# A change to a kernel

A Trainium2 kernel in Tile. Each change is traced through the code before it is run; then its result is given, and at the end why.

## The inputs

From the reference program:

~~~python
D_MODEL = 2048
BATCH = 1
SEQ = 256
DEPTH = 1
MLA_HEADS = 16
MLA_Q_RANK = 512
MLA_KV_RANK = 512
MLA_NOPE = 128
MLA_ROPE = 64
MLA_V = 128
MLA_QK_DIM = MLA_NOPE + MLA_ROPE
ROPE_THETA = 10000.0
FOX_HEADS = 16
FOX_HEAD_DIM = 128
FOX_FORGET_BIAS = 2.0
MLA_WIDTH = MLA_HEADS * MLA_V
FOX_WIDTH = FOX_HEADS * FOX_HEAD_DIM
MIX_WIDTH = MLA_WIDTH + FOX_WIDTH
Q_BLOCK = 128
PEER_HEADS = 8
PEER_QUERY_DIM = 256
PEER_HALF = PEER_QUERY_DIM // 2
PEER_N_KEYS = 128
PEER_N_EXPERTS = PEER_N_KEYS * PEER_N_KEYS
PEER_TOPK = 16
PEER_BLOCK = 128
NORM_EPS = 1e-6
IN_SPLIT_SIZES = (MLA_Q_RANK, MLA_KV_RANK, MLA_ROPE,
                  FOX_WIDTH, FOX_WIDTH, FOX_WIDTH, FOX_HEADS,
                  MLA_WIDTH, FOX_WIDTH)
IN_WIDTH = sum(IN_SPLIT_SIZES)
IN_SPLIT_POINTS = tuple(sum(IN_SPLIT_SIZES[:i + 1]) for i in range(len(IN_SPLIT_SIZES) - 1))
DEPTH_2 = 2
CHUNK = 64
LEFT_CHUNKS = 8
BAND = (LEFT_CHUNKS + 1) * CHUNK
MAX_REL = 128
N_MEM = 256
MIX_WIDTH_2 = D_MODEL
def setup_inputs(seed=0):
    out = dict(first_inputs(seed))
    for name, value in second_inputs(seed + 1).items():
        if name != "x":
            out[name + "_2"] = value
    return out
def setup_inputs(seed=0):
    import zlib
    import numpy as np
    out = dict(_drawn_inputs(seed))
    spreads = {}
    factors = {'mix_norm_g': 3.499,
     'b_gate': 6.941,
     'mla_q_latent_g': 7.222,
     'mla_kv_latent_g': 6.316,
     'mla_q_norm_g': 7.723,
     'mla_k_norm_g': 7.638,
     'fox_q_norm_g': 5.064,
     'fox_k_norm_g': 5.705,
     'mem_2': 7.218,
     'a_rel_bias_2': 8.0,
     'b_gate_w_2': 3.529,
     'b_gate_b_2': 8.0,
     'b_norm_g_2': 8.0,
     'w_mem_kv_2': 6.137}
    for name, (base, spread) in spreads.items():
        noise = np.random.default_rng([zlib.crc32(name.encode()), seed]).standard_normal(out[name].shape)
        drawn = base * np.exp(spread * noise) if base else spread * noise
        out[name] = __import__('jax').numpy.asarray(drawn.astype(out[name].dtype))
    for name, factor in factors.items():
        out[name] = (out[name] * factor).astype(out[name].dtype)
    return out
~~~

## The kernel

This version passes the check below. Parts that the changes do not touch are left out, as marked.

~~~python
import numpy as np
import concourse.bacc as _bacc
import concourse.bass as bass
import concourse.tile as tile
from concourse import bass_utils, mybir
from concourse._compat import with_exitstack
F = mybir.dt.float32
R = mybir.dt.float32r
B16 = mybir.dt.bfloat16
I32 = mybir.dt.int32
U32 = mybir.dt.uint32
AF = mybir.ActivationFunctionType
OP = mybir.AluOpType
AX = mybir.AxisListType
P = 128
D = 2048
KT = 16
# ... lines 18 to 25 left out
SPLIT_BUFS = 3
AHEAD = 2
NE = 16384
A1, B0, NB = 28, 82, 111
@with_exitstack
def tile_kernel(ctx, tc, a, o):
# ... lines 32 to 35 left out
    wp = ctx.enter_context(tc.tile_pool(name="wp", bufs=SPLIT_BUFS))
    dp = ctx.enter_context(tc.tile_pool(name="dp", bufs=1, space=bass.MemoryType.DRAM))
    ps = ctx.enter_context(tc.tile_pool(name="ps", bufs=2, space=bass.MemoryType.PSUM))
    V, S, G, PE = nc.vector, nc.scalar, nc.gpsimd, nc.tensor
    SYNC = mybir.DependencyInfo(mybir.DependencyClass.Sync, mybir.DependencyReason.DATA)
    uid = [0]
    def new(shape, dt=F, cls=None):
        n = 4 if dt != B16 else 2
        for s in shape[1:]:
            n *= s
        if cls is None:
            cls = next(c for c in SIZES if SIZES[c] >= n)
        uid[0] += 1
        return ar.tile(list(shape), dt, tag=cls, bufs=SLOTS[cls], name=f"{cls}_{uid[0]}")
    def const(shape, name, dt=F):
        return cp.tile(list(shape), dt, tag=name, name=name)
    def psum(tag, shape=(P, 512), dt=F):
# ... lines 53 to 56 left out
    def load(dst, src, q=None):
        (q or nc.sync).dma_start(dst, src)
    tasks = []
    class Task:
# ... lines 61 to 68 left out
        def finish(self):
            while not self.done:
                self.step()
    def spawn(gen):
        t = Task(gen)
        tasks.append(t)
        return t
# ... lines 76 to 80 left out
    def later(n, fn):
        def gen():
            for _ in range(n):
                yield
            fn()
        return spawn(gen())
# ... lines 87 to 90 left out
    def parts(i, kt):
        n = 1 if i == 0 else 2 if i < 4 else kt
        return [slice(k, k + n) for k in range(0, kt, n)]
    live = {"raw": [], 0: [], 1: []}
    loaded = [0]
    spare = {}
    def home(i):
        return srcs[i][3] if len(srcs[i]) > 3 else "raw"
    def load_raw(i):
        if i < len(srcs):
# ... lines 101 to 103 left out
            live[h].append(i)
            if h == "raw":
                t = wp.tile([P, kt, n], F, tag="raw", bufs=RAW_BUFS, name=f"raw{i}")
# ... lines 107 to 117 left out
    def split(i):
        if i < len(srcs):
            kt, n = srcs[i][1:3]
            live[home(i)].remove(i)
            r = raws.pop(i)
            hi = wp.tile([P, kt, n], R, tag="whi", bufs=SPLIT_BUFS, name=f"whi{i}")
            lo = wp.tile([P, kt, n], R, tag="wlo", bufs=SPLIT_BUFS, name=f"wlo{i}")
            for k in parts(i, kt):
                S.copy(hi[:, k], r[:, k])
                for j in range(k.start, k.stop) if short[0] else (k,):
                    V.tensor_sub(lo[:, j], r[:, j], hi[:, j].bitcast(F))
            splits[i] = (hi, lo)
    def nxt():
# ... lines 131 to 133 left out
        while loaded[0] < len(srcs) and len(live[home(loaded[0])]) < (RAW_BUFS if home(loaded[0]) == "raw" else 1):
# ... lines 135 to 137 left out
        return splits.pop(i)
    def job(src_list, fn):
        srcs.extend(src_list)
        jobs.append(fn)
    def run():
        for fn in jobs:
            fn()
        while tasks:
            tick()
    def mm3(out, xh, xl, wh, wl, first, last):
        PE.matmul(out, xh, wh, start=first, stop=False)
# ... lines 149 to 152 left out
    def chunk(src_list, xs, after, before=None, n=512):
        def fn():
# ... lines 155 to 159 left out
            for pi in range(np_):
                kt = src_list[pi][1]
                hi, lo = nxt()
                for k in range(kt):
                    for tt in range(2):
                        tk = slice(tt * P, tt * P + P)
                        mm3(acc[tt][:, :n], sel(xh, k0 + k)[:, tk], sel(xl, k0 + k)[:, tk], hi[:, k], lo[:, k],
# ... lines 167 to 183 left out
    def transposes(ins, evac):
        for b0 in range(0, len(ins), 2):
            nb = min(2, len(ins) - b0)
            pt = psum("bt", (P, 2, 256))
            for b in range(nb):
                for tt in range(2):
                    PE.transpose(pt[:, b, tt * P:(tt + 1) * P], ins[b0 + b][tt], ident)
            evac(b0, nb, pt[:, :nb])
    def evac_split(hi, lo, gain=None):
        def f(b0, nb, pt):
            if gain is None:
                S.copy(hi[:, b0:b0 + nb], pt)
                V.tensor_sub(lo[:, b0:b0 + nb], pt, hi[:, b0:b0 + nb].bitcast(F))
            else:
                for b in range(nb):
                    g = gain[:, b0 + b:b0 + b + 1]
                    S.activation(hi[:, b0 + b], pt[:, b], AF.Copy, scale=g)
                    V.scalar_tensor_tensor(lo[:, b0 + b], pt[:, b], g, hi[:, b0 + b].bitcast(F),
                                           op0=OP.mult, op1=OP.subtract)
        return f
    def square_sums(dst, src, scale):
        junk = new([P, src.shape[2]], cls="b512" if src.shape[2] <= 128 else "k2")
        for j in range(src.shape[1]):
            S.activation(junk, src[:, j], AF.Square, scale=scale, accum_out=dst[:, j:j + 1])
# ... lines 208 to 214 left out
        V.tensor_tensor(t, t, x, op=OP.min)
# ... lines 216 to 218 left out
        V.tensor_scalar(u, t, 1.0, None, op0=OP.add)
# ... lines 220 to 227 left out
        V.tensor_scalar(x, x, 0.0, None, op0=OP.min)
        V.tensor_sub(x, x, t)
    def causal_heads(parts, extra, bias, vt, y):
        prob, probT, rs = {}, {}, {}
        def scores(h):
# ... lines 233 to 239 left out
                              stop=extra is None and i == len(pp) - 1)
                if extra is not None:
                    extra(h, out, sc[:, 2 if q1 else 0], n)
            src = sc
            if bias is not None:
                src = new([P, 3, P], cls="k2")
                b = bias(h)
                V.tensor_tensor(src[:, 1:3], sc[:, 1:3], b, op=OP.add)
                V.tensor_tensor(src[:, 0], sc[:, 0], b[:, 1], op=OP.add)
            m = new([P, 4])
            pr = new([P, 3, P], cls="k2")
            V.tensor_reduce(m[:, 0:1], src[:, 0], axis=AX.X, op=OP.max, negate=True)
            V.tensor_reduce(m[:, 1:2], src[:, 1:3], axis=AX.XY, op=OP.max, negate=True)
            S.activation(pr[:, 0], src[:, 0], AF.Exp, bias=m[:, 0:1], accum_out=m[:, 2:3])
            S.activation(pr[:, 1:3], src[:, 1:3], AF.Exp, bias=m[:, 1:2], accum_out=m[:, 3:4])
            r = new([P, 2])
            V.reciprocal(r, m[:, 2:4])
            prob[h], rs[h] = pr, r
        def trans(h):
            pr = prob.pop(h)
            pt = psum("bt", (P, 3, P))
            for i in range(3):
                PE.transpose(pt[:, i], pr[:, i], ident)
            t = new([P, 3, P], cls="k2")
            V.tensor_copy(t, pt)
            probT[h] = t
        def values(h):
            t, r = probT.pop(h), rs.pop(h)
            py = psum("bs", (P, 2, P))
            PE.matmul(py[:, 0], t[:, 0], vt[:, 0, h], start=True, stop=True)
            PE.matmul(py[:, 1], t[:, 1], vt[:, 0, h], start=True, stop=False)
            PE.matmul(py[:, 1], t[:, 2], vt[:, 1, h], start=False, stop=True)
            for tt in range(2):
                S.activation(y[:, tt, h], py[:, tt], AF.Copy, scale=r[:, tt:tt + 1])
        for s in range(6):
            if s >= 2:
                values(s - 2)
            if 1 <= s <= 4:
                trans(s - 1)
# ... lines 279 to 290 stand in the diff
        gm = const([P, KT], "g_mix")
        V.memset(nhalf, -0.5)
        st["x"] = ([], [])
        for i in range(4):
            xr = new([P, 4, 256])
            xh, xl = new([P, 4, 256], R), new([P, 4, 256], R)
            for k in parts(i, 4):
                load(xr[:, k], a["xT"][:, 4 * i:4 * i + 4][:, k])
                if i == 0 and k.start == 0:
                    load(gm, a["g_mix"])
                    load_raw(0)
            if i:
                load_raw(i)
            for j in range(4):
                g = gm[:, 4 * i + j:4 * i + j + 1]
                S.activation(xh[:, j], xr[:, j], AF.Copy, scale=g)
                V.scalar_tensor_tensor(xl[:, j], xr[:, j], g, xh[:, j].bitcast(F), op0=OP.mult, op1=OP.subtract)
            st["x"][0].append(xh)
            st["x"][1].append(xl)
            if i < AHEAD:
                split(i)
        load_raw(4)
    def start2():
        q = nc.gpsimd
        xt = new([P, 2, D], cls="k16")
        st["xt0"] = xt
        for tt in range(2):
            load(xt[:, tt], a["x"][:, tt])
        for nm, shape in (("g_lat", [P, 8]), ("g_heads", [P, 8])):
            st[nm] = const(shape, nm)
            load(st[nm], a[nm], q)
        load(ident, a["c_ident"], q)
        tmp = new([P, 192])
        st["pos"], st["freq"] = new([P, 2], I32), tmp[:, 160:192]
        load(st["pos"], a["positions"], q)
        load(st["freq"], row(a["c_freq"], 32), q)
        for i, nm in enumerate(("q", "k")):
            st["g_rope_" + nm] = tmp[:, 64 * i:64 * i + 64]
            load(st["g_rope_" + nm], row(a["g_rope_" + nm], 64), q)
        st["b_forget"] = const([P, 16], "b_forget")
        load(st["b_forget"], row(a["b_forget"], 16), q)
        st["causal"] = new([P, P])
        load(st["causal"], a["c_causal"], q)
        st["tri"], st["ones"] = const([P, P], "tri"), const([P, P], "ones")
        load(st["tri"], a["c_tri"], q)
        spawn(start2_gen())
    def start2_gen():
        xt = st["xt0"]
        rx = const([P, 2], "rx")
        st["rx"] = rx
        ss, part = new([P, 2]), new([P, 2, 4])
        for tt in range(2):
            yield
            square_sums(part[:, tt], heads4(xt[:, tt]), 1.0)
        V.tensor_reduce(ss, part, axis=AX.X, op=OP.add)
        r = rstd(ss, 2, 1.0 / D, EPS)
        G.tensor_copy(rx, r)
        V.memset(st["ones"], 1.0)
        V.tensor_copy(identb, ident)
        V.tensor_copy(maskb, st.pop("causal"))
        gk = st["g_heads"]
        st["gq_mla"], st["gq_fox"] = const([P, 1], "gq_mla"), const([P, 1], "gq_fox")
        for nm, i, d in (("gq_mla", 0, 192.0), ("gq_fox", 2, 128.0)):
            V.tensor_mul(st[nm], gk[:, i:i + 1], gk[:, i + 1:i + 2])
            V.tensor_scalar(st[nm], st[nm], d ** -0.5, None, op0=OP.mult)
    def clear():
        for _ in range(16):
            yield
        z, last = new([P, 1024]), new([P, P])
# ... lines 360 to 371 stand in the diff
        spawn(clear())
    def rope_tables_gen():
        pf, fr = new([P, 2]), st["freq"]
        V.tensor_copy(pf, st["pos"])
        ang, k, t = new([P, 2, 32]), new([P, 2, 32]), new([P, 2, 32])
        for tt in range(2):
            V.tensor_scalar(ang[:, tt], fr, pf[:, tt:tt + 1], None, op0=OP.mult)
        yield
        magic = 12582912.0
        V.tensor_scalar(k, ang, 0.5 / PI, magic, op0=OP.mult, op1=OP.add)
        V.tensor_scalar(k, k, magic, None, op0=OP.subtract)
        rest = 2 * PI
        for bits in (7, 11, 15, None):
            c = rest if bits is None else np.floor(rest * 2.0 ** bits) / 2.0 ** bits
            rest -= c
            V.scalar_tensor_tensor(ang, k, -float(c), ang, op0=OP.mult, op1=OP.add)
        V.tensor_scalar(ang, ang, 3.1415925, -3.1415925, op0=OP.min, op1=OP.max)
        sn, cs = new([P, 2, 32]), new([P, 2, 32])
        yield
        S.activation(sn, ang, AF.Sin)
        S.activation(t, ang, AF.Sin, scale=0.5)
        yield
        V.tensor_mul(cs, t, t)
        V.tensor_scalar(cs, cs, -2.0, 1.0, op0=OP.mult, op1=OP.add)
        for nm, scale in (("q", 192.0 ** -0.5), ("k", 1.0)):
            g = st["g_rope_" + nm]
            tb = const([P, 2, 4, 32], "rope_" + nm)
            for tt in range(2):
                for i, (half, tr) in enumerate(((0, cs), (1, sn), (0, sn), (1, cs))):
                    V.scalar_tensor_tensor(tb[:, tt, i], g[:, half * 32:half * 32 + 32], scale, tr[:, tt],
                                           op0=OP.mult, op1=OP.mult)
            st["rope_" + nm] = tb
    def rope(dst, src, tb, tt, nh):
        def t(i):
            return tb[:, tt, i].unsqueeze(1).to_broadcast([P, nh, 32])
        x1, x2, o1, o2 = src[:, :, 0:32], src[:, :, 32:64], dst[:, :, 0:32], dst[:, :, 32:64]
        t1 = new([P, nh, 32])
        t2 = new([P, nh, 32])
# ... lines 410 to 417 left out
    def latent_cols(which, c0, c1):
        def after(acc):
# ... lines 420 to 426 left out
            if "lat" not in st:
                st["lat"] = new([P, 2, 2, 4, 256], R, cls="k16")
            hi, lo = (st["lat"][:, which == "ckv", i] for i in range(2))
            st[which] = (hi, lo)
            def gen():
# ... lines 432 to 440 left out
                transposes([[tok[:, tt, b * P:(b + 1) * P] for tt in range(2)] for b in range(4)],
                           evac_split(hi, lo, g))
            spawn(gen())
# ... lines 444 to 447 left out
    def kpe_after(acc):
# ... lines 449 to 453 left out
        for tt in range(2):
# ... lines 455 to 459 left out
        def gen():
# ... lines 461 to 475 left out
            S.copy(cum, pc.rearrange("p a b -> p (a b)"))
# ... lines 477 to 486 left out
        spawn(gen())
    yd = dp.tile([8, P, 2, 512], F, name="yd")
    def store_y(i, y):
        later(2, lambda: load(yd[i], y.rearrange("p a h d -> p a (h d)")))
    def norm_heads(acc, ss0, inv, key, gain, extra_scale=None, rope_src=None):
        outT = new([P, 4, 256])
        st[key] = outT
        ropeT = None
        if rope_src is not None:
            ropeT = new([P, 2, 256])
            st[key + "_r"] = ropeT
        tok = new([P, 2, 4, P])
        for tt in range(2):
            f = tok[:, tt].rearrange("p h d -> p (h d)")
            if extra_scale is None:
                S.copy(f, acc[tt])
            else:
                S.activation(f, acc[tt], AF.Copy, scale=extra_scale[:, tt:tt + 1])
        def gen():
# ... lines 506 to 520 left out
            def ev(b0, nb, pt):
                if gain is None:
                    S.copy(outT[:, b0:b0 + nb], pt)
# ... lines 524 to 530 left out
        return spawn(gen())
    att_queue = []
    def att_runner():
        while True:
# ... lines 535 to 537 left out
            for _ in att_queue.pop(0):
                yield
    def fox(g):
# ... lines 541 to 544 left out
        def v_after(acc):
# ... lines 546 to 548 left out
            def gen():
                qT, kT = st.pop("fqT" + str(g)), st.pop("fkT" + str(g))
                for t in (st["fq_task"], st["fk_task"]):
                    while not t.done:
# ... lines 553 to 560 left out
            def wait():
                while not (fq.done and fk.done):
                    yield
                yield from gen()
            return spawn(wait())
        return q_after, k_after, v_after
    def q_rope_after(j):
        def after(acc):
            raw = new([P, 2, 8, 64])
# ... lines 570 to 572 left out
            for tt in range(2):
                S.copy(raw[:, tt].rearrange("p h d -> p (h d)"), acc[tt])
            def gen():
                t = [new([P, 8, 64]) for _ in range(2)]
                for tt in range(2):
                    G.tensor_tensor(t[tt], raw[:, tt], raw[:, tt], op=OP.mult)
                yield
                for tt in range(2):
                    V.tensor_reduce(sq[:, tt], t[tt], axis=AX.X, op=OP.add)
                    rope(rot[:, tt], raw[:, tt], st["rope_q"], tt, 8)
            spawn(gen())
        return after
    def mla(g):
# ... lines 586 to 594 left out
        def v_after(acc):
            vt = new([P, 2, 4, P])
            for tt in range(2):
                S.copy(vt[:, tt].rearrange("p h d -> p (h d)"), acc[tt])
            qT, qr, kT, kr = (st.pop(n % g) for n in ("mqT%d", "mqT%d_r", "mkT%d", "mkT%d_r"))
            tq, tk = st["mq", g], st["mk", g]
            def gen():
                while not (tq.done and tk.done):
                    yield
                y = new([P, 2, 4, P])
                def parts(h):
                    pr = slice(64 * (h % 2), 64 * (h % 2) + 64)
# ... lines 607 to 611 left out
            st["att", g] = spawn(gen())
        return q_after, k_after, v_after
    jobs.append(start)
# ... lines 615 to 622 left out
    def mla_job(g, j):
# ... lines 624 to 626 left out
        elif j == 1:
# ... lines 628 to 632 left out
    def gate(c):
# ... lines 634 to 639 left out
        def after(acc):
            bg, y = st.pop(("gin", c))
            hi, lo = new([P, 4, 256], R), new([P, 4, 256], R)
            st["mT", c] = (hi, lo)
# ... lines 644 to 646 left out
            def gen():
# ... lines 648 to 650 left out
                for b0 in (0, 2):
                    yield
                    transposes([[z[:, tt, b * P:(b + 1) * P] for tt in range(2)] for b in range(b0, b0 + 2)],
                               evac_split(hi[:, b0:b0 + 2], lo[:, b0:b0 + 2]))
            st["mT_task", c] = spawn(gen())
        chunk(pieces(w1[13 + c]), xs, after, before=before)
    def wout(kg, first=False, last=False):
        for n in range(4):
            def fn(n=n):
                if first and n == 0:
# ... lines 661 to 664 left out
                for j in range(2):
                    c = 2 * kg + j
                    st["mT_task", c].finish()
                    mh, ml = st["mT", c]
                    hi, lo = nxt()
                    for k in range(4):
                        for tt in range(2):
                            tk = slice(tt * P, tt * P + P)
                            mm3(acc[tt], mh[:, k, tk], ml[:, k, tk], hi[:, k], lo[:, k],
# ... lines 674 to 683 left out
    def x_ready(n):
# ... lines 685 to 690 left out
        xa, hi, lo = st["xa"], new([P, 4, 256], R), new([P, 4, 256], R)
        st["h2"][0].append(hi)
        st["h2"][1].append(lo)
        def gen():
# ... lines 695 to 698 left out
            transposes([[xa[:, tt, (4 * n + b) * P:(4 * n + b + 1) * P] for tt in range(2)] for b in range(4)],
                       evac_split(hi, lo, st["g_ffn"][:, 4 * n:4 * n + 4]))
# ... lines 701 to 709 left out
        st["xr", n] = spawn(gen())
# ... lines 711 to 713 left out
    for g in range(1, 4):
        for j in range(3):
            mla_job(*small.pop(0))
            fox_job(g, j)
    for c in range(4, 8):
        mla_job(*small.pop(0))
        gate(c)
    mla_job(*small.pop(0))
# ... lines 722 to 729 left out
    xd = dp.tile([P, 2, D], F, name="xd")
    slot = {}
    def peer_start():
# ... lines 733 to 737 left out
        tc2 = const([P, 1], "token")
        load(tc2, bass.AP(tensor=a["c_iota"].tensor, offset=0, ap=[[1, P], [1, 1]]))
        st["sk"], st["iota"], st["token"] = sk, io, tc2
# ... lines 741 to 743 left out
        for i, nm in enumerate(("i1", "i2", "gt")):
            slot[nm] = t[:, i]
    def peer_q(c):
        def after(acc):
# ... lines 748 to 751 left out
            def gen():
                yield
                transposes([[tok[:, tt, b * P:(b + 1) * P] for tt in range(2)] for b in range(4)],
                           lambda b0, nb, pt: S.copy(qT[:, b0:b0 + nb], pt))
                yield
                scs = []
                for tt in range(2):
# ... lines 759 to 765 left out
                    S.copy(sc, p4)
                    scs.append(sc)
                yield
                yield from lists(c, 0, scs[0])
            st["pq", c] = spawn(gen())
# ... lines 771 to 780 left out
    def top16(val, iu, src, n):
        rest = new([P, n])
        V.max(val[:, 0:8], src)
        V.max_index(iu[:, 0:8], val[:, 0:8], src)
        V.match_replace(rest, val[:, 0:8], src, -3.0e38)
        V.max(val[:, 8:16], rest)
        V.max_index(iu[:, 8:16], val[:, 8:16], rest)
    def route():
        for tt in range(2):
            s, ix = slot["s"][:, tt], slot["i"][:, tt]
            ts, tp = new([P, 8, 16]), new([P, 8, 16])
            hi, lo = new([P, 8, 16]), new([P, 8, 16])
            i16 = st["iota"][:, :16]
            for h in range(8):
                while ("pq", h // 2) not in st or not st["pq", h // 2].done:
                    yield
                if tt and h % 2 == 0:
                    yield from lists(h // 2, 1, st["scores", h // 4][:, h // 2 % 2])
                cand = new([P, 16, 16])
                V.tensor_tensor(cand, s[:, 2 * h].unsqueeze(2).to_broadcast([P, 16, 16]),
                                s[:, 2 * h + 1].unsqueeze(1).to_broadcast([P, 16, 16]), op=OP.add)
                if h % 2 == 0:
                    tu = new([P, 2, 16], U32)
                top16(ts[:, h], tu[:, h % 2], cand.rearrange("p a b -> p (a b)"), 256)
                if tt:
                    yield
                if h % 2 == 0:
                    yield
                    continue
                h0, hs = h - 1, slice(h - 1, h + 1)
                V.tensor_copy(tp[:, hs], tu)
                V.tensor_scalar(hi[:, hs], tp[:, hs], 1.0 / 16, -0.46875, op0=OP.mult, op1=OP.add)
                V.tensor_scalar(hi[:, hs], hi[:, hs], 12582912.0, None, op0=OP.add)
                V.tensor_scalar(hi[:, hs], hi[:, hs], 12582912.0, None, op0=OP.subtract)
                V.scalar_tensor_tensor(lo[:, hs], hi[:, hs], -16.0, tp[:, hs], op0=OP.mult, op1=OP.add)
                eqs = [new([P, 2, 16, 16], cls="k2") for _ in range(2)]
                for eq, sel in zip(eqs, (hi, lo)):
                    V.tensor_tensor(eq, sel[:, hs].unsqueeze(3).to_broadcast([P, 2, 16, 16]),
                                    i16.unsqueeze(1).unsqueeze(1).to_broadcast([P, 2, 16, 16]), op=OP.is_equal)
                src = ix.rearrange("p (h c) k -> p h c k", c=2)[:, hs]
                for which, eq in enumerate(eqs):
                    (V if tt else G).tensor_tensor(eq, eq, src[:, :, which].unsqueeze(2).to_broadcast([P, 2, 16, 16]), op=OP.mult)
                yield
                for eq, nm in zip(eqs, ("i1", "i2")):
                    V.tensor_reduce(slot[nm][:, tt, 16 * h0:16 * h0 + 32].rearrange("p (h k) -> p h k", h=2), eq,
                                    axis=AX.X, op=OP.add)
            nm8, sm = new([P, 8]), new([P, 8])
            V.tensor_scalar(nm8, ts[:, :, 0], -1.0, None, op0=OP.mult)
            V.tensor_tensor(ts, ts, nm8.unsqueeze(2).to_broadcast([P, 8, 16]), op=OP.add)
            S.activation(ts, ts, AF.Exp)
            V.tensor_reduce(sm, ts, axis=AX.X, op=OP.add)
            V.reciprocal(sm, sm)
            V.tensor_tensor(slot["gt"][:, tt].rearrange("p (h k) -> p h k", h=8), ts,
                            sm.unsqueeze(2).to_broadcast([P, 8, 16]), op=OP.mult)
            if tt == 0:
# ... lines 836 to 848 stand in the diff
            yield
        while not st["scatter", 1].done:
            yield
        st["list"] = spawn(list_experts())
# ... lines 853 to 864 stand in the diff
            yield
        gt, group = slot["gt"][:, tt], []
        for k0 in range(0, P, 4):
            for k in range(k0, k0 + 4):
# ... lines 869 to 875 stand in the diff
            st["hits"] = new([P, 2, P])
            spawn(find_hits(0, 1))
# ... lines 878 to 916 stand in the diff
        cat, catT, num = new([P, 3, P]), new([P, 3, P]), new([P, 4])
        V.tensor_scalar(hits, hits, 0.0, None, op0=OP.is_gt)
        V.tensor_tensor(cat[:, 1], hits[:, 0], hits[:, 1], op=OP.mult)
        for i in (0, 2):
            V.tensor_tensor(cat[:, i], hits[:, i // 2], cat[:, 1], op=OP.subtract)
        V.tensor_reduce(num[:, 0:3], cat, axis=AX.X, op=OP.add)
        V.tensor_tensor(num[:, 3:4], num[:, 0:1], num[:, 1:2], op=OP.add)
        before = new([P, P])
        V.tensor_tensor(before, st["tri"], ident, op=OP.subtract)
        yield
        pt = psum("bt", (P, 3, P))
        for i in range(3):
            PE.transpose(pt[:, i], cat[:, i], ident)
        V.tensor_copy(catT, pt)
        yield
        pc = psum("bs", (P, 3, P))
        for i in range(3):
            PE.matmul(pc[:, i], before, num[:, i:i + 1].to_broadcast([P, P]), start=True, stop=False)
            PE.matmul(pc[:, i], catT[:, i], st["tri"], start=False, stop=i == 0)
            if i:
                n = 0 if i == 1 else 3
                PE.matmul(pc[:, i], st["ones"], num[:, n:n + 1].to_broadcast([P, P]), start=False, stop=True)
        pn = psum("bt", (P, 4))
        PE.matmul(pn, st["ones"], num, start=True, stop=True)
        rank, q, ea = new([P, 3, P]), new([P, P]), new([P, P])
        V.scalar_tensor_tensor(rank, pc, -1.0, cat, op0=OP.add, op1=OP.mult)
        tot, fl, flag = new([P, 4]), new([P, 4]), const([P, 1], "flag", I32)
        V.tensor_copy(tot, pn)
        yield
        rk = new([P, P])
        V.tensor_reduce(rk, rank.rearrange("p a i -> p i a"), axis=AX.X, op=OP.add)
        V.tensor_reduce(ea, cat.rearrange("p a i -> p i a"), axis=AX.X, op=OP.add)
        V.tensor_scalar(ea, ea, -float(1 << 20), float(1 << 20), op0=OP.mult, op1=OP.add)
        V.tensor_scalar(q, rk, 1.0 / P, -127.0 / 256, op0=OP.mult, op1=OP.add)
        V.tensor_scalar(q, q, 12582912.0, None, op0=OP.add)
        V.tensor_scalar(q, q, 12582912.0, -float(NE - 1), op0=OP.subtract, op1=OP.mult)
        V.scalar_tensor_tensor(q, rk, float(P), q, op0=OP.mult, op1=OP.add)
        V.tensor_tensor(q, q, ea, op=OP.add)
        pu, ids = new([P, P], U32), new([P, P])
        V.tensor_copy(pu, q)
        V.tensor_scalar(fl[:, 0:1], st["token"], float(P), None, op0=OP.mult)
        V.tensor_scalar(ids, st["iota"], fl[:, 0:1], None, op0=OP.add)
        yield
        V.tensor_scalar(fl[:, 1:2], tot[:, 0:1], float(P * A1), None, op0=OP.is_lt)
        V.tensor_scalar(fl[:, 2:3], tot[:, 3:4], float(P * B0), None, op0=OP.is_gt)
        V.tensor_tensor(tot[:, 3:4], tot[:, 3:4], tot[:, 2:3], op=OP.add)
        V.tensor_scalar(fl[:, 3:4], tot[:, 3:4], float(P * NB), None, op0=OP.is_gt)
        V.tensor_reduce(tot[:, 0:1], fl[:, 1:4], axis=AX.X, op=OP.add)
        V.tensor_copy(flag, tot[:, 0:1])
        st["flag"] = flag
        group = []
        for k in range(P):
            group.append(scatter("list", ls, pu[:, k:k + 1], ids[:, k:k + 1]))
            if k % 4 == 3:
                yield
        yield
        short[0] = False
        lt = new([P, P])
        after_all(nc.sync.dma_start(lt, lsr).ins, group)
        yield
        lw, lv = new([P, P], U32), new([P, P], U32)
        V.tensor_copy(lw, lt)
        V.tensor_scalar(lt, lt, float(NE - 1), None, op0=OP.min)
        V.tensor_copy(lv, lt)
        st["lw"], st["lv"] = lw, lv
    stored = set()
    def expert_u(c):
        def after(acc):
            tok = new([P, 2, 512])
            for tt in range(2):
                S.activation(tok[:, tt], acc[tt], AF.Copy, scale=st["rh"][:, tt:tt + 1])
            aT = new([P, 4, 256])
            def gen():
                yield
# ... lines 991 to 1014 stand in the diff
                st["first"] = spawn(first_factors())
        chunk(pieces(a["peer_u"][c]), lambda: st["h2"], after, before=before)
    order = [0, 1]
    half = (B0 - A1) // 2
    for i in range(max(B0 - A1, 1)):
        order.append(A1 + i)
        if i < half:
            order += range(2 + i * (A1 - 2) // half, 2 + (i + 1) * (A1 - 2) // half)
        else:
            n = B0 - A1 - half
            order += range(B0 + (i - half) * (NB - B0 - 3) // n, B0 + (i - half + 1) * (NB - B0 - 3) // n)
    order += range(NB - 3, NB)
    assert sorted(order) == list(range(NB))
    groups = (NB + 3) // 4
    def gather(dst, src, idx):
        G.indirect_dma_start(dst, None, src, bass.IndirectOffsetOnAxis(ap=idx, axis=0), bounds_check=src.shape[0] - 1, oob_is_err=True)
    def rows_of(b):
# ... lines 1032 to 1053 stand in the diff
            yield
        factors_split(0)
    def spill():
        st["first"].finish()
        rv = nc.values_load(st["flag"][0:1, 0:1], min_val=0, max_val=3)
        with tc.If(rv > 0):
            rows = new([P, 2, D], cls="k16")
# ... lines 1061 to 1069 stand in the diff
                for n in range(4):
                    x = new([P, 512])
                    load(x, xd[:, tt, n * 512:(n + 1) * 512])
                    V.tensor_tensor(x, acc[n], x, op=OP.add)
                    load(xd[:, tt, n * 512:(n + 1) * 512], x)
    def expert_v(i):
        b = order[i]
        tiles = [tt for tt in range(2) if (b < B0, b >= A1)[tt]]
        firsts = [order.index(0), min(order.index(x) for x in range(A1, NB))]
        lasts = [max(order.index(x) for x in range(B0)), max(order.index(x) for x in range(A1, NB))]
        def fn():
            if i == 0:
                st["vacc"] = [[psum("acc") for _ in range(4)], [psum(t) for t in ("bt", "bt", "bs", "bs")]]
            wh, wl = st["w", i // 4]
            hi, lo = nxt()
            factors_in(i + 8)
            if i % 4 == 2:
                factors_split(i // 4 + 1)
            if i == NB - 8:
                st["xa"] = new([P, 2, D], cls="k16")
                load(st["xa"], xd)
            for tt in tiles:
                acc = st["vacc"][tt]
                h, l = (w[:, i % 4, tt * P:tt * P + P] for w in (wh, wl))
                first, last = i == firsts[tt], i == lasts[tt]
                if last:
                    for n in range(4):
                        mm3(acc[n], h, l, hi[:, n], lo[:, n], first, True)
                    evac(tt, acc)
                else:
                    for n in range(4):
                        PE.matmul(acc[n], h, hi[:, n], start=first, stop=False)
                        PE.matmul(acc[n], h, lo[:, n], start=False, stop=False)
                    for n in range(4):
                        PE.matmul(acc[n], l, hi[:, n], start=False, stop=False)
            tick()
        job([(rows_of(b), 4, 512, i % 5 - 3 if i % 5 >= 3 and 5 <= i < NB - 8 else "raw")], fn)
    def evac(tt, acc):
        xa = st["xa"]
# ... lines 1109 to 1111 left out
        if tt:
            for n in range(4):
                x2_ready(n).finish()
            load(xd, xa)
    def mem_tile(j, wide=False):
        if j == 0:
            st["mem"] = (new([P, KT, 256], R, cls="k16") if wide else [], [])
        raw = new([P, 4, 256])
        load(raw, a["memT"][:, 4 * j:4 * j + 4])
        hi, lo = st["mem"][0][:, 4 * j:4 * j + 4] if wide else new([P, 4, 256], R), new([P, 4, 256], R)
        st["mem"][1].append(lo)
        if not wide:
            st["mem"][0].append(hi)
        def make():
            S.copy(hi, raw)
            G.tensor_tensor(lo, raw, hi.bitcast(F), op=OP.subtract)
        later(2, make)
    def x2_ready(n, plain=True):
        if n == 0:
            st["x2"] = ([], [])
        xa, hi, lo = st["xa"], new([P, 4, 256], R), new([P, 4, 256], R)
        st["x2"][0].append(hi)
        st["x2"][1].append(lo)
        def gen():
            for b0 in (0, 2):
                yield
                transposes([[xa[:, tt, (4 * n + b) * P:(4 * n + b + 1) * P] for tt in range(2)]
                            for b in range(b0, b0 + 2)], evac_split(hi[:, b0:b0 + 2], lo[:, b0:b0 + 2]))
            yield
        return spawn(gen())
    def to_heads(key, scale):
        def after(acc):
            tok = new([P, 2, 512])
            outT = new([P, 4, 256])
            st[key] = outT
# ... lines 1147 to 1152 left out
            st[key + "_task"] = spawn(gen())
        return after
    def to_tokens(key):
        def after(acc):
            vt = new([P, 2, 4, P])
            st[key] = vt
            for tt in range(2):
                S.copy(vt[:, tt].rearrange("p h d -> p (h d)"), acc[tt])
# ... lines 1161 to 1164 left out
    def gate_logits(l):
        def after(acc):
            tok = new([P, 2, 16])
            for tt in range(2):
                S.copy(tok[:, tt], acc[tt])
            lg = new([P, 2, 256])
            st["lgs"] = [new([P, 512], R) for _ in range(2)]
# ... lines 1172 to 1174 left out
            def gen():
# ... lines 1176 to 1190 left out
                V.scalar_tensor_tensor(ll, f, 1.0 / 16, lh.bitcast(F), op0=OP.mult, op1=OP.subtract)
            st["lg_task"] = spawn(gen())
        return after
    def gla_constants(l):
        ws = new([P, 3, 8, P], cls="k16")
        N0, N1, gg = new([P, 8, P], R), new([P, 4, P], R), new([P, P])
# ... lines 1197 to 1201 left out
    def gla(l):
# ... lines 1203 to 1206 left out
        ws, N0, N1, gg = st.pop("gla")
        msk, f, qf = (ws[:, i] for i in range(3))
        def gen():
            S.copy(N0, f)
            S.copy(N1, qf[:, :4])
            while not (tq.done and tl.done):
# ... lines 1213 to 1215 left out
            for hp in range(2):
                kx = new([P, P])
                for tt in range(2):
                    tk = slice(tt * P, tt * P + P)
                    q, k = qkT[:, hp, tk], qkT[:, 2 + hp, tk]
# ... lines 1221 to 1232 left out
                    for e in range(2):
                        pr, h = slice(64 * e, 64 * e + 64), 2 * hp + e
# ... lines 1235 to 1244 left out
                        if tt:
# ... lines 1246 to 1248 left out
                            S.copy(ax, px)
# ... lines 1250 to 1254 left out
                        S.copy(y[:, tt, h], po)
# ... lines 1256 to 1260 left out
        st["y_task", 2] = spawn(gen())
    def band(l, g):
        qT, kT, vt = st["aq"], st["ak"], st["av"]
        tq, tk = st["aq_task"], st["ak_task"]
        y = new([P, 2, 4, P])
        st["y", g] = y
        bs = st.pop("a_bias")
        def gen():
            while not (tq.done and tk.done):
                yield
            yield from causal_heads(lambda h: [(qT[:, h], kT[:, h])], None, lambda h: bs[:, h], vt, y)
        st["y_task", g] = spawn(gen())
    def memory(l):
        qT, kT, vt = st["mq"], st["memk"], st["memv"]
        tq, tk = st["mq_task"], st["memk_task"]
        y = new([P, 2, 4, P])
        st["y", 3] = y
        def gen():
            while not (tq.done and tk.done):
                yield
            pend = {}
            for s in range(6):
                if s >= 2:
                    h = s - 2
                    pT, r = pend.pop(("t", h))
# ... lines 1286 to 1291 left out
                if 1 <= s <= 4:
                    h = s - 1
                    pr, r = pend.pop(("p", h))
# ... lines 1295 to 1299 left out
                    pend["t", h] = (pT, r)
                if s < 4:
# ... lines 1302 to 1311 left out
                    pend["p", h] = (pr, r)
                yield
        st["y_task", 3] = spawn(gen())
    def z_gate(i):
        def after(acc):
            st["y_task", i].finish()
# ... lines 1318 to 1321 left out
            hi, lo = new([P, 4, 256], R), new([P, 4, 256], R)
            st["yT"][0].append(hi)
            st["yT"][1].append(lo)
# ... lines 1325 to 1327 left out
            def gen():
                yield
                transposes([[z[:, tt, b * P:(b + 1) * P] for tt in range(2)] for b in range(4)], evac_split(hi, lo))
            st["yT_task", i] = spawn(gen())
        return after
    def out2(l):
        def rows(n):
# ... lines 1335 to 1341 left out
        def factors(tt):
# ... lines 1343 to 1372 left out
        for n in range(4):
            def fn(n=n):
                if n == 0:
                    st["stats"] = new([P, 2, 4, 6])
                if n == 2:
                    for i in range(4):
                        rows(i)
# ... lines 1380 to 1382 left out
                for pi in range(4):
                    if n == 0:
                        st["yT_task", pi].finish()
# ... lines 1386 to 1394 left out
                    for tts in ((0,), (1,)) if tail and end else ((0, 1),):
                        for pj, hi, lo in w:
                            for k in range(4):
                                for tt in tts:
                                    tk = slice(tt * P, tt * P + P)
                                    mm3(acc[tt], yh[pj][:, k, tk], yl[pj][:, k, tk], hi[:, k], lo[:, k],
                                        pj == 0 and k == 0, pj == 3 and k == 3)
                        if pi == 3:
                            for tt in tts:
                                add(n, tt, acc)
                                if end:
                                    factors(tt)
# ... lines 1407 to 1409 left out
                    if end and l == 0:
                        st["ln_task"] = spawn(gen())
# ... lines 1412 to 1415 left out
    def layer(l):
# ... lines 1417 to 1424 left out
        def to_pairs(acc, b, scale):
# ... lines 1426 to 1432 left out
            st["bqk_task"] = spawn(gen())
# ... lines 1434 to 1441 left out
        def av_after(g):
            def f(acc):
                to_tokens("av")(acc)
# ... lines 1445 to 1452 left out
        if l == 1:
            mem_kv(l)
            jobs.append(lambda: st["ln_task"].finish())
# ... lines 1456 to 1466 left out
    jobs.append(lambda: st.__setitem__("route", spawn(route())))
# ... lines 1468 to 1472 left out
    jobs.append(spill)
# ... lines 1474 to 1478 left out
def prep(inp):
# ... lines 1480 to 1492 left out
    for g in range(4):
        for j in range(3):
            cols.append(np.arange(o[3 + j] + 512 * g, o[3 + j] + 512 * g + 512))
    cols.append(np.arange(o[7], o[9]))
# ... lines 1497 to 1551 left out
def kernel(**inputs):
# ... lines 1553 to 1556 left out
    out = nc.dram_tensor("out_0_dram", (P, 2, D), F, kind="ExternalOutput").ap()
# ... lines 1558 to 1563 left out
~~~

## The check

Each version is built for the chip and then run in the instruction-level simulator with its race detector on. The run must end, and the outputs must be finite and agree with the reference within bounds. A version can fail by a data race, a semaphore race, a deadlock, NaN or inf, wrong values, a read of memory that it has not written, or a refusal by the build. The simulator fills memory that was never written with NaN and refuses most reads of bytes that still belong to an earlier tile. Tile gives a tile its slot at its first write; tiles of one tag take their slots in the order in which the code first writes them, while other ready work may be reordered; a deadlock over slots is found when the kernel is built.

## Change 1, to the kernel above

~~~diff
--- before.py
+++ after.py
@@ -279,12 +279,11 @@
             if s < 4:
                 scores(s)
             yield
-    gm = [dp.tile([NE * P, 1], F, name="gm%d" % tt) for tt in range(2)]
-    wd = dp.tile([NE + 1, 256], F, name="wd")
+    wd = dp.tile([NE + 1, 512], F, name="wd")
     ls = dp.tile([NE, 1], F, name="ls")
-    gmt = [g.rearrange("(i c j t) o -> c i j (t o)", i=P, c=32, j=4) for g in gm]
-    gmp = [g.rearrange("(i d j t) o -> d i j (t o)", i=P, d=16, j=8) for g in gm]
+    wd1 = wd.rearrange("e (t o) -> (e t) o", o=1)
     wdt = wd[:NE].rearrange("(i c j) t -> c i j t", i=P, c=32)
+    wdp = wd[:NE].rearrange("(i d j) t -> d i j t", i=P, d=16)
     lsr = ls.rearrange("(p j) o -> p (j o)", p=P)
     st = {}
     def start():
@@ -360,12 +359,10 @@
         V.memset(z, 0.0)
         V.memset(last, float(NE))
         yield
-        for g in gm:
-            gz = g.rearrange("(p k) o -> p (k o)", p=P)
-            for i in range(16):
-                load(gz[:, 1024 * i:1024 * i + 1024], z)
-                yield
-        load(wd[NE:NE + 1], z[0:1, 0:256])
+        for c in range(32):
+            load(wdt[c][:, :, 256:512], z.rearrange("p (j t) -> p j t", j=4))
+            yield
+        load(wd[NE:NE + 1], z[0:1, 0:512])
         load(lsr, last)
     def rope_tables():
         spawn(rope_tables_gen())
@@ -836,13 +833,14 @@
                 slot["ex"], slot["au"] = new([P, 2, 2, P]), new([P, 2, P], U32)
             ex, au, ad = slot["ex"][:, tt, 0], slot["au"][:, tt], new([P, P])
             V.scalar_tensor_tensor(ex, slot["i1"][:, tt], float(P), slot["i2"][:, tt], op0=OP.mult, op1=OP.add)
-            V.tensor_scalar(ad, ex, float(P), st["token"], op0=OP.mult, op1=OP.add)
+            V.tensor_scalar(ad, ex, 512.0, 256.0 + P * tt, op0=OP.mult, op1=OP.add)
+            V.tensor_scalar(ad, ad, st["token"], None, op0=OP.add)
             eh, ah = (x.rearrange("p (h k) -> p h k", h=8) for x in (ex, ad))
             eq, twice = new([P, 7, 7, 7], cls="k2"), new([P, 7, 7])
             V.tensor_tensor(eq, eh[:, 1:8, 0:7].unsqueeze(3).to_broadcast([P, 7, 7, 7]),
                             eh[:, 0:7, 9:16].unsqueeze(2).to_broadcast([P, 7, 7, 7]), op=OP.is_equal)
             V.tensor_reduce(twice, eq, axis=AX.X, op=OP.max)
-            V.scalar_tensor_tensor(ah[:, 1:8, 0:7], twice, float(1 << 22), ah[:, 1:8, 0:7], op0=OP.mult, op1=OP.add)
+            V.scalar_tensor_tensor(ah[:, 1:8, 0:7], twice, float(1 << 24), ah[:, 1:8, 0:7], op0=OP.mult, op1=OP.add)
             V.tensor_copy(au, ad)
             st["scatter", tt] = spawn(scatter_gates(tt, ex, au, slot["ex"][:, tt, 1]))
             short[0] = True
@@ -853,12 +851,15 @@
     def after_all(ins, group):
         for x in group:
             tc.add_manual_dep(ins, x.name, SYNC, reason="all of the group have landed")
-    def scatter(key, dst, idx, src, first=()):
+    def beside(ins, key, others):
+        for k in others:
+            tc.declare_no_dep(ins, group=k, reason="distinct elements")
+        tc.add_to_no_dep_group(key, ins)
+    def scatter(key, dst, idx, src, first=(), others=()):
         ins = G.indirect_dma_start(dst, bass.IndirectOffsetOnAxis(ap=idx, axis=0), src, None, bounds_check=dst.shape[0] - 1,
                                    oob_is_err=False).ins
         after_all(ins, first)
-        tc.declare_no_dep(ins, group=key, reason="distinct rows")
-        tc.add_to_no_dep_group(key, ins)
+        beside(ins, key, (key,) + others)
         return ins
     def scatter_gates(tt, ex, au, total):
         while tt and not st["scatter", 0].done:
@@ -869,7 +870,8 @@
                 same = new([P, P])
                 V.scalar_tensor_tensor(same, ex, ex[:, k:k + 1], gt, op0=OP.is_equal, op1=OP.mult, accum_out=total[:, k:k + 1])
             for k in range(k0, k0 + 4):
-                group.append(scatter("gates%d" % tt, gm[tt], au[:, k:k + 1], total[:, k:k + 1], group[k - 8:k - 7] if k >= 8 else ()))
+                group.append(scatter("gates%d" % tt, wd1, au[:, k:k + 1], total[:, k:k + 1], group[k - 8:k - 7] if k >= 8 else (),
+                                     ("gates%d" % (1 - tt), "gelus", "hits0")))
             yield
         st["group", tt] = group
         if tt == 0:
@@ -878,39 +880,20 @@
     def find_hits(tt, pace):
         for _ in range(2):
             yield
-        ready.append(tt)
         pend = []
         for d in range(16 + 2 * pace):
             if d < 16:
                 gt = new([P, 8, P])
-                after_all(nc.sync.dma_start(gt, gmp[tt][d]).ins, st["group", tt])
+                ins = nc.sync.dma_start(gt, wdp[d][:, :, 256 + P * tt:256 + P * tt + P]).ins
+                after_all(ins, st["group", tt])
+                beside(ins, "hits%d" % tt, ("gates0", "gates1"))
                 pend.append(gt)
             if d >= 2 * pace:
                 e = d - 2 * pace
                 V.tensor_reduce(st["hits"][:, tt, 8 * e:8 * e + 8], pend[e], axis=AX.X, op=OP.max)
             if d % pace == pace - 1:
                 yield
-        st["factors", tt] = spawn(early_factors(tt))
-    ready, early = [], ([], [])
-    def gates_in(dst, c, tt):
-        after_all(nc.sync.dma_start(dst, gmt[tt][c]).ins, st["group", tt])
-    def early_factors(tt):
-        tk = slice(tt * P, tt * P + P)
-        pend = []
-        for j in range(len(early[tt]) + 2):
-            if j < len(early[tt]):
-                c = early[tt][j]
-                while c not in stored:
-                    yield
-                ga = new([P, 2, 4, P])
-                gates_in(ga[:, 0], c, tt)
-                load(ga[:, 1], wdt[c][:, :, tk])
-                pend.append(ga)
-            if j >= 2:
-                ga = pend[j - 2]
-                V.tensor_tensor(ga[:, 1], ga[:, 1], ga[:, 0], op=OP.mult)
-                later(1, lambda c=early[tt][j - 2], ga=ga: load(wdt[c][:, :, tk], ga[:, 1]))
-            yield
+        st["found", tt] = True
     def list_experts():
         yield from find_hits(1, 3)
         hits = st["hits"]
@@ -991,24 +974,10 @@
                 transposes([[tok[:, tt, b * P:(b + 1) * P] for tt in range(2)] for b in range(4)],
                            lambda b0, nb, pt: S.activation(aT[:, b0:b0 + nb], pt, AF.Gelu))
                 yield
-                gt, have = st.pop(("g", c), (None, ()))
-                if len(have) == 2:
-                    av = aT.rearrange("p i (a t) -> p a i t", a=2)
-                    V.tensor_tensor(av, av, gt, op=OP.mult)
-                elif have:
-                    V.tensor_tensor(aT[:, :, 0:P], aT[:, :, 0:P], gt[:, 0], op=OP.mult)
-                yield
-                load(wdt[c], aT)
+                beside(nc.sync.dma_start(wdt[c][:, :, 0:256], aT).ins, "gelus", ("gates0", "gates1"))
                 stored.add(c)
             st["u", c] = spawn(gen())
         def before():
-            if ready:
-                gt = new([P, 2, 4, P])
-                for tt in ready:
-                    gates_in(gt[:, tt], c, tt)
-                st["g", c] = gt, tuple(ready)
-            for tt in range(len(ready), 2):
-                early[tt].append(c)
             if c >= 28:
                 mem_tile(c - 28, True)
             if c == 31:
@@ -1032,22 +1001,25 @@
         return lambda t: gather(t.rearrange("p k n -> p (k n)"), a["peer_v"], st["lv"][:, b:b + 1])
     def factors_in(i):
         if i < NB:
-            if i % 4 == 0:
-                st["wr", i // 4] = new([P, 4, 256])
-            gather(st["wr", i // 4][:, i % 4], wd, st["lw"][:, order[i]:order[i] + 1])
+            if i % 2 == 0:
+                st["wr", i // 2] = new([P, 2, 512])
+            gather(st["wr", i // 2][:, i % 2], wd, st["lw"][:, order[i]:order[i] + 1])
     def factors_split(g):
         if g < groups:
-            raw, hi, lo = st.pop(("wr", g)), new([P, 4, 256], R), new([P, 4, 256], R)
-            n = len(order[4 * g:4 * g + 4])
-            S.copy(hi[:, :n], raw[:, :n])
-            V.tensor_sub(lo[:, :n], raw[:, :n], hi[:, :n].bitcast(F))
+            hi, lo = new([P, 4, 256], R), new([P, 4, 256], R)
+            for j in range(2):
+                n = len(order[4 * g + 2 * j:4 * g + 2 * j + 2])
+                if n:
+                    raw, hs = st.pop(("wr", 2 * g + j)), slice(2 * j, 2 * j + n)
+                    f = raw[:, :n, 0:256]
+                    V.tensor_tensor(f, f, raw[:, :n, 256:512], op=OP.mult)
+                    S.copy(hi[:, hs], f)
+                    V.tensor_sub(lo[:, hs], f, hi[:, hs].bitcast(F))
             st["w", g] = hi, lo
     def first_factors():
         while len(stored) < 32:
             yield
         st["list"].finish()
-        for tt in range(2):
-            st["factors", tt].finish()
         for i in range(4):
             factors_in(2 * i)
             factors_in(2 * i + 1)
@@ -1061,9 +1033,10 @@
             for tt, blocks in enumerate((range(B0, P), list(range(A1)) + list(range(NB, P)))):
                 acc = [psum("acc") for _ in range(4)]
                 for i, b in enumerate(blocks):
-                    f = new([P, 256])
+                    f = new([P, 512])
                     gather(rows[:, i % 2], a["peer_v"], st["lv"][:, b:b + 1])
                     gather(f, wd, st["lw"][:, b:b + 1])
+                    V.tensor_tensor(f[:, 0:256], f[:, 0:256], f[:, 256:512], op=OP.mult)
                     for n in range(4):
                         PE.matmul(acc[n], f[:, tt * P:tt * P + P], rows[:, i % 2, n * 512:(n + 1) * 512],
                                   start=i == 0, stop=i == len(blocks) - 1)
~~~

### Trace

1. Hunks in order.
- H1: `gm` goes; DRAM tile `wd` widens to [NE+1, 512]; new views `wd1` (element rows), `wdp`.
- H2: `clear` zeroes `wdt[c][:, :, 256:512]` for 32 chunks, and row NE over 512 columns.
- H3: scatter address becomes `ex*512 + 256 + P*tt + token`; the duplicate offset becomes 1<<24.
- H4: new helper `beside`; `scatter` gains `others`.
- H5: gate scatters target `wd1`, declared free of the other gates group, "gelus", "hits0".
- H6: `find_hits` reads `wdp[d]` gate columns; `ready`, `early`, `gates_in`, `early_factors` go.
- H7: `expert_u` stores `aT` to `wdt[c][:, :, 0:256]` in group "gelus"; gate prefetch goes.
- H8: `factors_in` gathers 512-wide rows into [P,2,512] tiles; `factors_split` multiplies the halves.
- H9: `spill` gathers [P,512] and multiplies the halves.

2. Layout. `wd1` has 16385*512 = 8,389,120 rows. `wdt[c]` is [128, 4, 512] with row e = 128i + 4c + j; `wdp[d]` has e = 128i + 8d + j. Both cover rows 0 to 16383 once. The tile is 32 MiB of DRAM; the old tiles held 16 + 2*8 MiB, so the total is unchanged.

3. Clear. `z` is [P,1024]; the view `p (j t) -> p j t` with j=4 gives [P,4,256], matching the slice. c=0 covers rows 128i+0..3, c=31 rows 128i+124..127. Row NE gets all 512 columns from `z[0:1, 0:512]`. The loop still yields 32 times, as 2*16 did. Every gate column is zero before use, provided the scatters follow, which step 5 tests.

4. Addresses. The largest valid address is 16383*512 + 256 + 128 + 127 = 8,388,607 = 2^23 − 1, exact in fp32. For tt=0, ex=5, token=3: 2560+256+3 = 2819, row 5, column 259. For tt=1 the column is 387. Is a duplicate still discarded? `ad + 2^24` may round but is at least 16,777,472, above `bounds_check` 8,389,119, and `oob_is_err=False` skips it. The old 1<<22 would have fallen inside the new range; the change closes that. Within one scatter the 128 partitions carry distinct tokens, so indices are unique. The second `tensor_scalar` takes `st["token"]`, an fp32 [P,1] SBUF pointer, a legal VectorE operand; its neighbours chain through `ad`.

5. Are the scatters ordered after the clear? `beside` drops edges only against named groups. The clear loads use plain `load` and join no group, so each scatter keeps its write-after-write edge to them on `wd`. `clear` is spawned near the rope tables, and the printed flow places `route` much later. The clear of `lsr` keeps its place after the loop.

6. Scatter against scatter. Within one tt, `group[k-8:k-7]` still orders k after k−8, unchanged, and the `twice` mask is unchanged apart from the constant. Gates0 writes columns 256..383 and gates1 columns 384..511: disjoint, so the declared independence is true.

7. Scatter against "gelus". The stores write columns 0..255; every in-bounds scatter address has column ≥ 256. The declaration appears on both sides (`others` in H5, `beside` in H7), so either trace order is covered and no byte is shared.

8. Hits loads. Declaring no dependence on the own gates group removes the automatic edge, but `after_all(ins, st["group", tt])` gives Sync edges to all 128 scatters. Could the declaration cancel the manual edges? `scatter` uses the same sequence, `after_all` and then a declaration against its own group, to keep k after k−8; here both calls likewise stand in that order. How the builder combines the two, the Trainium skill does not say. On the printed lines the edges are present. `find_hits(0, 1)` is spawned after `st["group", 0]` is set, and `list_experts` after `st["scatter", 1].done`. Hits0 reads 256..383 while gates1 writes 384..511: no shared bytes. Hits1 reads 384..511, and gates0 touches none of them.

9. Hits against "gelus". No declaration exists, so any edge Tile draws follows trace order, which cannot form a cycle. A hits load delayed behind a gelu store costs time only. The bytes read are cleared or scattered values, never NaN, and `gt` stays [P,8,P].

10. Gathers of `wd`. `gather` is in no group, so it depends on the traced writers of `wd`. Are all traced earlier? `first_factors` loops on `len(stored) < 32` and then calls `st["list"].finish()`, which implies both scatter groups are traced. The Trainium skill, "DMA: Bandwidth & Descriptors", states that DMAs through one queue are unordered without a completion wait, so GpSimd issue order gives nothing here. A second path closes it: `lw` derives from `hits`, whose loads waited on every gate scatter. The gelu stores are independent only of gates groups, so their edge to the gathers stays. Rows 0..NE−1 get columns 0..255 from 32 stores; row NE is zero throughout.

11. Removed waits. `st["factors", tt].finish()` goes together with the tasks it waited on. No printed line still names `ready`, `early`, `gm` as a DRAM list, `gmt` or `("g", c)`; the `gm` in `start` is a local constant. One `yield` fewer per chunk only advances the store.

12. Factor indexing. `first_factors` issues i=0..7 into `wr` 0..3; `factors_split(0)` pops `wr` 0 and 1. At `expert_v` i=0, `factors_in(8)` opens `wr` 4. At i=2, `factors_in(10)` opens `wr` 5 and split(1) pops 2, 3. At i=50, split(13) pops 26, 27 (entries 52..55, gathered by i=47). Last: NB=111, groups=28; at i=106 split(27) takes j=0 with `order[108:110]`, n=2, `wr` 54, and j=1 with `order[110:112]`, n=1, `wr` 55, slot 0 only, written at i=102. `hi[:, 2:3]` serves i=110, and slot 3 is never read. Column t of the gelu half pairs with gate column 256+t, the same token.

13. Operands. `f *= raw[..., 256:512]` has output equal to the first input and disjoint from the second, all starting at partition 0. `S.copy` to R and `tensor_sub` keep their earlier form. In `spill`, `f` becomes 2 KiB, and the matmul reads the product in columns 0..255.

14. Slots. A `wr` tile is 2*512*4 = 4096 bytes, the same class as before, but twice as many live. Around i=2: `wr` 2..5, `w` 0 (two tiles), and new `hi`, `lo`: about eight, against about seven before. At `first_factors` four raw tiles plus two stand beside the memory tiles. In exchange the prefetched `("g", c)` and `ga` tiles of that class are gone. `SLOTS` and `SIZES` are left out. The order within `factors_split` is multiply, then first write of `hi`; releases of the earlier `w` tiles depend on earlier matmuls, so no cycle appears in the printed lines.

15. Weighing. No fault is certain. The possible ones are a slot shortage in the 4 KiB class (step 14, undecidable from printed lines) and a lost edge on the hits loads. The riskiest new access is the `wdp[d]` read beside live scatters into the same tile, closed by `after_all(ins, st["group", tt])` and by disjoint column ranges. The version is expected to pass.

Verdict before the run: it passes the check (chance of passing: 72 in 100).

### Result

The version failed with a data race.

~~~text
RaceCondition: Single-core race (core 0)
READ(wd_75) without proper synchronization with prior op WRITE(wd_75) that updates DMASW2_49 to 32, but this READ only waited on DMASW2_49 >= 16. Both are SDMA packets (numbered per (queue, engine) ring, over the whole run, in the order their producers registered them): prior is packet #10 on SWDGE queue 0 (qPoolDynamic) engine 10; current is packets on HWDGE queue of SP (qSPDynamicHW) engines 0,1,2,3,4,5,6,7,8,9,10,11,12,13,14,15 (#297 on engine 0): different DMA queues, and nothing but a waited semaphore orders packets across queues. Remedy: wait the earlier DMA's semaphore before issuing th [cut]
Prior Instruction I-7768 :  PL DMACopy wait:S[DVE_49]>=708 out=[dt.float32@wd_75_set:[[1, 8389120], [1, 1]]] in=[dt.float32@k2_755_7688_set+128:[[512, 128], [1, 1]], dt.uint32@k1_756_7689_set:[[256, 128], [1, 1]], R[Pool_val_8389119_7766]] queue=qPoolDynamic mode=Copy oob_is_err=False cce_op=AluOpType.bypass single_packet=False ant_dge_precooked=False  update:S[DMASW2_49]+=16
Current Instruction I-10007 :  SP DMACopy wait:S[DMAHW1_49]>=592 out=[dt.float32@k4_1012_10006_set:[[1024, 128], [128, 8], [1, 128]]] in=[dt.float32@wd_75_set+256:[[65536, 128], [512, 8], [1, 128]]] queue=qSPDynamicHW mode=Copy oob_is_err=True cce_op=AluOpType.bypass single_packet=False ant_dge_precooked=True  update:S[DMAHW1_49]+=16
~~~

## Trying a fix

The READ is I-10007: `wd_75` from +256, pattern 65536/512/1, so `wdp[0]` for tt=0 in `find_hits`. The prior WRITE, I-7768, takes its data at +128 of the `slot["ex"]` tile and index column 0: scatter k=0 of "gates0". It raises DMASW2_49 to 32; the READ waited for 16. The remedy text is cut. `after_all` names this scatter, but `beside(ins, "hits%d" % tt, ("gates0", "gates1"))` then declares the load free of it, which likely drops manual and automatic edges alike. Step 8 took them as present. Both accesses use the tt=0 columns, so "distinct elements" is false there. The repair must keep the own group's edges; naming only the other group does so for hits0 and hits1, whatever the call order. `scatter` and "gelus" declare only disjoint writes.

~~~diff
--- before.py
+++ after.py
@@ -887,5 +887,5 @@
                 ins = nc.sync.dma_start(gt, wdp[d][:, :, 256 + P * tt:256 + P * tt + P]).ins
                 after_all(ins, st["group", tt])
-                beside(ins, "hits%d" % tt, ("gates0", "gates1"))
+                beside(ins, "hits%d" % tt, ("gates%d" % (1 - tt),))
                 pend.append(gt)
             if d >= 2 * pace:
~~~

Each hits load again keeps its edges to all 128 scatters of its own token half, as the old `gm` loads did; the remaining declaration concerns other columns only. No tile or count changes. The added edges point only backwards in the trace, so a new cycle is unlikely. The main risk is a second hidden race: the later gathers of `wd` need every "gelus" store, and overlapping declared-free scatters may have displaced some of those edges. Passing is likelier than not. Chance of passing: 74 in 100.

The patched version passed the check.

The run confirms that with "gates%d" % tt out of the hits load's declaration the race is gone and nothing else fails; the patched version was not run on a chip. The patch cures the fault and gives up only an overlap that was never safe. "`scatter` and "gelus" declare only disjoint writes" is false: `scatter_gates` also names "hits0", a read, for gates0 too, where the bytes are shared. That name belongs to tt=1 alone. Nor are the writes of one gates group all disjoint: two heads of a token can pick the same expert, and `twice` discards only repeats between slots 9..15 of one head and slots 0..6 of the next. The other repeats write the same sum to the same element, and the declaration drops the automatic edges between them.

## Why change 1 failed

The deciding rule is in the Trainium skill, "DMA: Bandwidth & Descriptors": a DMA that reads what an earlier DMA wrote must wait for its completion semaphore. Before the change the `gm` loads had `after_all` and no declaration against any group. A chip would be harmed: the load can see cleared zeros, and a hit expert can then drop out of the list.

The trace in hindsight. Step 8 asked "Could the declaration cancel the manual edges?" and closed with "On the printed lines the edges are present", leaning on the same call order in `scatter`. The analogy proved nothing: no run shows that the k−8 edge in `scatter` survives its declaration either, so "still orders k after k−8" in step 6 is unverified. The patched version keeps that call order and passes, but there the declaration no longer names the scatters that `after_all` waits on.

The printed code showed the contradiction. Step 8 itself had hits0 reading 256..383 and step 6 had gates0 writing 256..383, so `reason="distinct elements"` was false for a read-after-write pair. That should have counted as a fault.

Step 10's "whose loads waited on every gate scatter" and step 15's "closed by `after_all(ins, st["group", tt])`" are false of the failing version for the same reason. The counts in steps 2, 4 and 12 hold on recount, but for 1 KiB that the wider row NE adds to step 2's total. Step 14's "about seven before" is a miscount: `wr` 1 and 2, the two tiles of `w` 0 and the new pair make six.

To carry over. When a change adds `declare_no_dep` to a DMA, compare its byte range with that of every group named. If the two share bytes and either of them writes those bytes, do not count on an order between them, even where `add_manual_dep` was called on that pair just before, unless another path of waits gives one.
